# A change to a kernel

A Trainium2 kernel in raw Bass. Each change is traced through the code before it is run; then its result is given, and at the end why.

## The inputs

From the reference program:

~~~python
D_MODEL = 1024
BATCH = 1
SEQ = 512
DEPTH = 2
HEAD_DIM = 64
N_ATTN_HEADS = 8
N_IDX_HEADS = 4
IDX_DIM = 64
TOPK_MAX = 256
POOL_WINDOWS = (2, 4, 8, 16)
N_POOL_GROUPS = 4
POOL_GROUP_DIM = 64
N_MEM_HEADS = 4
N_MEM = 256
D_FF = 2816
Q_BLOCK = 128
EPS = 1e-6
ATTN_W = N_ATTN_HEADS * HEAD_DIM
POOL_W = N_POOL_GROUPS * POOL_GROUP_DIM
MEM_W = N_MEM_HEADS * HEAD_DIM
D_MIX = ATTN_W + POOL_W + MEM_W
IN_SIZES = (ATTN_W, ATTN_W, ATTN_W, N_IDX_HEADS * IDX_DIM, IDX_DIM, N_IDX_HEADS, POOL_W, MEM_W)
IN_OFFSETS = tuple(sum(IN_SIZES[:i + 1]) for i in range(len(IN_SIZES) - 1))
D_IN = sum(IN_SIZES)
kernel_name = "hybrid_dsa_pool_memory_macaron"
_drawn_inputs = setup_inputs
def setup_inputs(seed: int = 0) -> dict:
    key = jax.random.key(seed)
    ks = jax.random.split(key, 24)
    f32 = jnp.float32
    def nrm(k, shape, fan_in):
        return jax.random.normal(k, shape, f32) * (fan_in ** -0.5)
    def gain(k, shape):
        return 1.0 + 0.02 * jax.random.normal(k, shape, f32)
    return {
        "x": jax.random.normal(ks[0], (BATCH, SEQ, D_MODEL), f32),
        "mem": jax.random.normal(ks[1], (BATCH, N_MEM, D_MODEL), f32),
        "ffn1_norm": gain(ks[2], (DEPTH, D_MODEL)),
        "ffn1_gate": nrm(ks[3], (DEPTH, D_MODEL, D_FF), D_MODEL),
        "ffn1_up": nrm(ks[4], (DEPTH, D_MODEL, D_FF), D_MODEL),
        "ffn1_down": nrm(ks[5], (DEPTH, D_FF, D_MODEL), D_FF),
        "mix_norm": gain(ks[6], (DEPTH, D_MODEL)),
        "mem_norm": gain(ks[7], (DEPTH, D_MODEL)),
        "w_in": nrm(ks[8], (DEPTH, D_MODEL, D_IN), D_MODEL),
        "q_norm": gain(ks[9], (DEPTH, HEAD_DIM)),
        "k_norm": gain(ks[10], (DEPTH, HEAD_DIM)),
        "w_pool": nrm(ks[11], (DEPTH, N_POOL_GROUPS, POOL_GROUP_DIM, POOL_GROUP_DIM), POOL_GROUP_DIM),
        "pool_scale": gain(ks[12], (DEPTH, POOL_W)),
        "w_mem_kv": nrm(ks[13], (DEPTH, D_MODEL, 2 * MEM_W), D_MODEL),
        "mq_norm": gain(ks[14], (DEPTH, HEAD_DIM)),
        "mk_norm": gain(ks[15], (DEPTH, HEAD_DIM)),
        "w_out": nrm(ks[16], (DEPTH, D_MIX, D_MODEL), D_MIX),
        "ffn2_norm": gain(ks[17], (DEPTH, D_MODEL)),
        "ffn2_gate": nrm(ks[18], (DEPTH, D_MODEL, D_FF), D_MODEL),
        "ffn2_up": nrm(ks[19], (DEPTH, D_MODEL, D_FF), D_MODEL),
        "ffn2_down": nrm(ks[20], (DEPTH, D_FF, D_MODEL), D_FF),
    }
def setup_inputs(seed=0):
    import zlib
    import numpy as np
    out = dict(_drawn_inputs(seed))
    spreads = {}
    factors = {'ffn1_norm': 3.304,
     'mix_norm': 2.688,
     'mem_norm': 8.0,
     'q_norm': 8.0,
     'k_norm': 8.0,
     'pool_scale': 4.439,
     'mq_norm': 8.0,
     'mk_norm': 8.0,
     'ffn2_norm': 4.679}
    for name, (base, spread) in spreads.items():
        noise = np.random.default_rng([zlib.crc32(name.encode()), seed]).standard_normal(out[name].shape)
        drawn = base * np.exp(spread * noise) if base else spread * noise
        out[name] = __import__('jax').numpy.asarray(drawn.astype(out[name].dtype))
    for name, factor in factors.items():
        out[name] = (out[name] * factor).astype(out[name].dtype)
    return out
~~~

## The kernel

This version passes the check below. Parts that the changes do not touch are left out, as marked.

~~~python
import concourse.bass as bass
from concourse import mybir
P = 128
D = 1024
T = 512
LAYERS = 2
HD = 64
HEADS = 8
IDX_HEADS = 4
MEM_HEADS = 4
MEM = 256
FF = 2816
TOPK = min(256, T // 4)
WINDOWS = (2, 4, 8, 16)
EPS = 1e-6
DC = D // P
TT = T // P
MT = MEM // P
FC = FF // P
SLOT = DC * P
RING = 4
MIX_SLOTS = (("iq", 2), ("ik", 1), ("iw", 1), ("av", 4), ("aq", 4), ("ak", 4), ("mq", 2), ("pu", 2),
             ("mk", 2), ("mv", 2), ("out", 8))
FFN_SLOTS = 2 * FC + FC
MIX_BASE = {}
# ... lines 26 to 29 left out
FFN_BASE = (0, _at)
SLOTS = _at + FFN_SLOTS
assert SLOTS % RING == 0
G_FFN1, G_MIX, G_FFN2, G_MEM = 0, DC, 2 * DC, 3 * DC
G_Q, G_K, G_MQ, G_MK, G_POOL = (4 * DC + i for i in range(5))
PARAMS = 4 * DC + 4 + 2
ZT = HEADS // 2 * 2 + MEM_HEADS // 2
NORMED = ZT + MEM_HEADS // 2
Z_ROWS = 2 * ZT
MK_ROW = 32
MK_ROWS = 2 * (NORMED - ZT)
NROW = MK_ROW + MK_ROWS
C_ID = 0
C_ONES = C_ID + P
C_BLOCK = C_ONES + P
C_CAUSAL = C_BLOCK + P
C_SEL = C_CAUSAL + T
C_SEL_MK = C_SEL + ZT * Z_ROWS
C_INV = C_SEL_MK + (NORMED - ZT) * MK_ROWS
C_INVW = C_INV + 2 * 16
C_EPS = C_INVW + 2
CONSTS = C_EPS + 1
X_PARTS = 4
NEG = -1e30
TAKEN = -3e38
ROUNDS = TOPK // 8
FIRST_ROUNDS = ROUNDS - ZT
UNITS_PER_TILE = HEADS + MEM_HEADS
UNITS = TT * UNITS_PER_TILE
POOL_UNITS = (28, 31)
LAG = 3
OUT_ROUND_UNITS = (9, 11, 21, 23)
OUT_ORDER = [4, 5, 0, 1, 2, 3, 6, 7]
FILL = {UNITS - 1: 0, UNITS: 1, UNITS + 1: 4, UNITS + LAG - 1: 2, UNITS + LAG: 3}
ORDER = [0, 1, 2, 3, 4, 5, 6, 7, 8, 9, "mk"]
NORM_ORDER = [0, 4, 1, 5, 2, 6, 3, 7, 8, 9, 10, 11]
NORM_EARLY = 8
POOL_CHAIN = 14
ROUND_CHAIN = 2 * (TT - 1)
DVE_CHAIN = 104
def build(nc, x_t, mem_t, weights, pool_w, params, consts, spreads, out):
    f32, f32r = mybir.dt.float32, mybir.dt.float32r
    ALU, ACT = mybir.AluOpType, mybir.ActivationFunctionType
    ds = bass.ds
    base = -(-nc.sbuf_base // 64) * 64
    tile_b = T * 4
    def place(name, cols, at, dt=f32, parts=P):
        return nc.alloc_sbuf_tensor_at(name, [parts, cols], dt, offset=at)
    cursor = [base]
    def new(name, cols, dt=f32, parts=P):
        at = cursor[0]
        cursor[0] += -(-cols * 4 // 64) * 64
        return place(name, cols, at, dt, parts)
    x = new("x", DC * T)
    h_at = cursor[0]
    h_hi = new("h_hi", DC * T, f32r)
    h_lo = new("h_lo", DC * T, f32r)
    raw = new("raw", RING * SLOT)
    w_hi = new("w_hi", RING * SLOT, f32r)
    w_lo = new("w_lo", RING * SLOT, f32r)
    a_hi_at = cursor[0]
    a_hi = new("a_hi", FC * T, f32r)
    a_lo_at = cursor[0]
    a_lo = new("a_lo", FC * T, f32r)
    r = new("r", T)
    t1 = new("t1", 2 * T)
    t2 = new("t2", 2 * T)
    const = new("const", CONSTS)
    par = new("par", LAYERS * PARAMS)
    wpool = new("wpool", 2 * P)
    cols = new("cols", TT + TT * IDX_HEADS)
    rmem_col = new("rmem_col", MT)
    spread = new("spread", NORMED * P, f32r, NROW)
    assert cursor[0] <= nc.sbuf_usable_end, cursor[0]
    y_hi, y_lo = a_hi, a_lo
# ... lines 105 to 141 left out
    bank = [nc.alloc_psum_tensor(f"bank{i}", [P, 512], f32) for i in range(8)]
    logit_bank = [bank[0], bank[1], bank[4]]
    def chunk(t, j, n=T, size=None):
        return t[:, j * n:j * n + (size or n)]
    def con(at, n=1, parts=P):
        return const[0:parts, at:at + n]
    def sem(name):
        return nc.alloc_semaphore(name)
    w_loaded = [sem(f"w_loaded{i}") for i in range(RING)]
    w_hi_done = sem("w_hi_done")
    w_ready = sem("w_ready")
    slot_done = sem("slot_done")
    acc_done = sem("acc_done")
# ... lines 155 to 160 left out
    x_new = sem("x_new")
    hi_ready = sem("hi_ready")
# ... lines 163 to 209 left out
    ypool_lo = sem("ypool_lo")
# ... lines 211 to 219 left out
    y_ready = sem("y_ready")
# ... lines 221 to 224 left out
    ACC = 7
    ACC_BASE = (0, FC * ACC, FC * ACC + 8 * ACC)
    ACC_LAYER = ACC * (2 * FC + 8)
    def unit(n):
        s, h = divmod(n, UNITS_PER_TILE)
        i = TT - 1 - s
        is_mem = h >= HEADS
        return i, (h - HEADS if is_mem else h), is_mem, (MT if is_mem else i + 1)
    def group_end(g):
        s, is_mem = divmod(g, 2)
        return s * UNITS_PER_TILE + (UNITS_PER_TILE if is_mem else HEADS)
    group_after = {group_end(g): g for g in range(2 * TT)}
    def y_bank(g):
        return bank[6 if g % 2 else 5]
    def spread_bank(k):
        return bank[k % 3 if k < NORM_EARLY else (7, 6)[k % 2]]
    def query_tile(g):
        return TT - 1 - g // 2
    passed = sem("passed")
    def wait_apart(eng, s, value):
        eng.wait_ge(s, value)
        eng.sem_inc(passed, 1)
    def on_vector(n):
        return n % 2 == 1
    def group_start(g):
        return group_end(g) - (MEM_HEADS if g % 2 else HEADS)
    def copy_pt(eng, copy, l, n):
        blocks = unit(n)[3]
        eng.wait_ge(ptp_done, l * UNITS + (n + 1))
        if n >= 2:
            eng.wait_ge(pv_done, l * UNITS + (n - 1))
        copy(pt[n % 2][:, 0:blocks * P], bank[2 + n % 2][:, 0:blocks * P])\
            .then_inc(pt_ready[n % 2], 1)
    def head_rms(j):
        return (slice(0, Z_ROWS), T) if j < ZT else (slice(MK_ROW, NROW), MEM)
    with nc.Block() as block:
        @block.sync
        def _(sp):
            def load(n, pos, first=False):
                if not first:
                    sp.wait_ge(w_ready, n + (1 - RING))
                src = weights[ds(n, 1), :, :].rearrange("a p n -> (a p) n")
                sp.dma_start(raw[:, pos * SLOT:(pos + 1) * SLOT], src).then_inc(w_loaded[pos], 16)
# ... lines 268 to 280 left out
            for pos in range(RING):
                sp.wait_ge(w_loaded[pos], 16 * (LAYERS * SLOTS // RING + 1))
            for j in range(DC):
                sp.wait_ge(x_new, 3 * DC * LAYERS + j + 1)
# ... lines 285 to 287 left out
        def _(pool):
            G = nc.gpsimd
            steps = [0]
            def rest(l, n):
                pos = n[1] % RING
                s = slice(pos * SLOT, (pos + 1) * SLOT)
                pool.wait_ge(w_hi_done, l * SLOTS + n[0] + (n[1] + 1))
                G.tensor_tensor(out=w_lo[:, s], in0=raw[:, s], in1=w_hi[:, s].bitcast(f32),
                                op=ALU.subtract).then_inc(w_ready, 1)
            def step(l, ins):
                steps[0] += 1
                ins.then_inc(pool_chain, 1)
                pool.wait_ge(pool_chain, l * POOL_CHAIN + steps[0])
# ... lines 301 to 304 left out
                    def shifted_sum(p0, dst, src, by):
                        G.tensor_tensor(out=dst[p0:P, by:T], in0=src[p0:P, by:T],
                                        in1=src[p0:P, 0:T - by], op=ALU.add)
                        step(l, G.tensor_copy(dst[p0:P, 0:by], src[p0:P, 0:by]))
# ... lines 309 to 324 left out
            ahead = MIX_BASE["out"]
            with pool.Fori(0, LAYERS) as l:
                with pool.Fori(0, ahead // RING) as i:
                    for pos in range(RING):
                        rest(l, (i * RING, pos))
                for n in range(ahead // RING * RING, ahead):
                    rest(l, (0, n))
                for k, j in enumerate(NORM_ORDER):
                    t = chunk(z, j) if j < ZT else chunk(mk, j - ZT, MEM)
                    pool.wait_ge(zhi_ready, l * NORMED + (k + 1))
                    G.tensor_tensor(out=zn_lo[j], in0=t, in1=zn_hi[j].bitcast(f32),
# ... lines 336 to 338 left out
                for n in range(ahead, first):
                    rest(l, (0, n))
                with pool.Fori(0, (SLOTS - first) // RING) as i:
                    for pos in range(RING):
                        rest(l, (i * RING, first + pos))
            assert steps[0] == POOL_CHAIN, steps[0]
        @block.tensor
        def _(pe):
            def mm(out_, lhsT, rhs, start=True, stop=True):
                return nc.tensor.matmul(out_, lhsT, rhs, start=start, stop=stop, skip_group_check=True)
            def passes(out_, w, act, start, stop):
                (whi, wlo), (ahi, alo) = w, act
                mm(out_, whi, ahi, start, False)
                mm(out_, whi, alo, False, False)
                return mm(out_, wlo, ahi, False, stop)
            def weight(pos, at, n=P):
                s = slice(pos * SLOT + at, pos * SLOT + at + n)
                return w_hi[:, s], w_lo[:, s]
            def pair(hi, lo, at, n=T):
                return hi[:, at:at + n], lo[:, at:at + n]
            def project_first(l, ph, n):
                for i in range(2):
                    pe.wait_ge(w_ready, l * SLOTS + (n + i + 1))
                    for part in range(2):
                        for k in range(DC):
                            if i == 0 and part == 0:
                                pe.wait_ge(hi_ready, (l * 3 + ph) * DC + (k + 1))
                            mm(bank[i][:, :], weight((n + i) % RING, k * P)[part], chunk(h_hi, k),
                               part == 0 and k == 0, False)
                for i in range(2):
                    for k in range(DC):
                        if i == 0:
                            pe.wait_ge(lo_ready, (l * 3 + ph) * DC + (k + 1))
                        last = mm(bank[i][:, :], weight((n + i) % RING, k * P)[0], chunk(h_lo, k),
                                  False, k == DC - 1)
                    last.then_inc(slot_done, 1)
            def project(l, n, to, hi, lo, width=T):
                pe.wait_ge(w_ready, l * SLOTS + (n + 1))
                for k in range(DC):
                    last = passes(to, weight(n % RING, k * P), pair(hi, lo, k * width, width),
                                  k == 0, k == DC - 1)
                last.then_inc(slot_done, 1)
            def token_sums(l, ph):
                pe.wait_ge(consts_loaded, 16)
                pe.wait_ge(ssq_ready, l * 3 + (ph + 1))
                mm(bank[4][:, :], con(C_ONES, P), chunk(sq, 0)).then_inc(sum_done, 1)
            def accumulate(pos, hi, lo, start, stop, banks=range(DC), at=0):
                for i, j in enumerate(banks):
                    last = passes(bank[j][:, :], weight(pos, j * P), (hi, lo), start, stop)
                    if at + i < ACC:
                        last.then_inc(acc_done, 1)
                    else:
                        last.then_inc(slot_done, 1)
            def ffn(l, e):
                ph, ffn_at = 2 * e, FFN_BASE[e]
                def gate_up(f, half):
                    n = ffn_at + 2 * half
                    pe.wait_ge(gu_free, (l * 2 + e) * FC + (f + (half + 1)))
                    at = l * SLOTS + ffn_at + f * 2 + 2 * half
                    for up in range(2):
                        pos = (n + up) % RING
                        pe.wait_ge(w_ready, at + (up + 1))
                        for k in range(DC):
                            last = passes(bank[2 * half + up][:, :], weight(pos, k * P),
                                          pair(h_hi, h_lo, k * T), k == 0, k == DC - 1)
                        last.then_inc(slot_done, 1)
                pe.wait_ge(gu_free, (l * 2 + e) * FC + 1)
                project_first(l, ph, ffn_at)
                token_sums(l, ph)
                gate_up(0, 1)
                with pe.Fori(1, FC // 2) as i:
                    gate_up(i * 2, 0)
                    gate_up(i * 2, 1)
                down_at = ffn_at + 2 * FC
                def down(f, off, start=False, stop=False, **part):
                    at = l * SLOTS + down_at + f + off
                    pe.wait_ge(w_ready, at + 1)
                    pe.wait_ge(a_lo_ready, (l * 2 + e) * FC + (f + (off + 1)))
                    fo = f * T + off * T
                    pos = (down_at + off + (f if isinstance(f, int) else 0)) % RING
                    accumulate(pos, a_hi[:, ds(fo, T)], a_lo[:, ds(fo, T)], start, stop, **part)
                pe.wait_ge(rms_ready, l * 3 + (ph + 1))
                down(0, 0, start=True, banks=range(4, DC))
                pe.wait_ge(gu_free, (l * 2 + e) * FC + (FC + 2))
                down(0, 0, start=True, banks=range(4), at=4)
                down(0, 1)
                with pe.Fori(0, (FC - 2) // RING - 1) as i:
                    for off in range(RING):
                        down(i * RING, 2 + off)
                for off in range(RING):
                    down(FC - RING, off, stop=off == RING - 1)
            def mix(l):
                def at(name, i=0):
                    return MIX_BASE[name] + i
                def heads_sum(j):
                    pe.wait_ge(zsq_ready, l * (ZT + 1) + (j + 1))
                    if ORDER[j] == "mk":
                        for i in range(2):
                            last = mm(bank[6][MK_ROW:NROW, 0:MEM],
                                      con(C_SEL_MK + i * MK_ROWS, MK_ROWS),
                                      t1[:, (j % 2) * T + i * MEM:(j % 2) * T + (i + 1) * MEM],
                                      i == 0, i == 1)
                    else:
                        last = mm(bank[6][0:Z_ROWS, :], con(C_SEL + ORDER[j] * Z_ROWS, Z_ROWS),
                                  chunk(t1, j % 2), j == 0, j == ZT - 1)
                    last.then_inc(zsum_done, 1)
# ... lines 445 to 449 left out
                def project_v(s):
                    n = at("av", s)
                    pe.wait_ge(w_ready, l * SLOTS + (n + 1))
                    for half in range(2):
                        k = 2 * s + half
                        whi, wlo = weight(n % RING, half * T, T)
                        for i in range(TT):
                            hhi, hlo = pair(h_hi, h_lo, k * T + i * P, P)
                            last = passes(bank[4 + i][:, :], (hhi, hlo), (whi, wlo),
                                          k == 0, k == DC - 1)
                    last.then_inc(slot_done, 1)
# ... lines 461 to 484 left out
                pe.wait_ge(mssq_ready, l + 1)
                mm(bank[2][:, 0:MEM], con(C_ONES, P), sq[:, 0:MEM]).then_inc(msum_done, 1)
                def project_z(t, name, i):
                    if t < 6:
                        pe.wait_ge(relu_ready, (l + 1) * 12)
                    elif t == 6:
                        pe.wait_ge(mrms_ready, l + 1)
                    elif t == 7:
                        pe.wait_ge(cols_ready, l + 1)
                    else:
                        pe.wait_ge(proj_ready, l * 17 + (t - 3))
                    project(l, at(name, i), bank[t % 4][:, :], h_hi, h_lo)
# ... lines 497 to 516 left out
                def spread_rms(k):
# ... lines 518 to 527 left out
                    elif k == NORM_EARLY + 1:
                        pe.wait_ge(hrms_ready, (l + 1) * 2)
                    else:
                        pe.wait_ge(zn_ready, l * NORMED + (k - 1))
                    if j == ZT:
                        pe.wait_ge(hr_lo_ready, l * 2 + 2)
                    rows, n = head_rms(j)
                    to = spread_bank(k)[:, 0:n]
                    mm(to, spread[rows, j * P:(j + 1) * P], hr_hi[rows, 0:n], True, False)
                    mm(to, spread[rows, j * P:(j + 1) * P], hr_lo[rows, 0:n], False, True)\
                        .then_inc(spread_done, 1)
                spread_rms(0)
# ... lines 540 to 547 left out
                spread_rms(6)
                pe.wait_ge(w_ready, l * SLOTS + (at("mv") + 2))
                for i in range(MT):
                    for k in range(DC):
                        s, q = divmod(k, 4)
                        last = passes(bank[5][:, i * MEM:(i + 1) * MEM],
                                      pair(m_hi, m_lo, k * MEM + i * P, P),
                                      weight(at("mv", s) % RING, q * MEM, MEM), k == 0, k == DC - 1)
                        if i == MT - 1 and q == 3:
                            last.then_inc(slot_done, 1)
                    if i == 0:
                        spread_rms(7)
                        heads_sum(10)
                pools_after = max(g for n, g in group_after.items() if n + 2 < POOL_UNITS[0])
                def pool_map(i):
                    pe.wait_ge(pool_w_loaded, (l + 1) * 16)
                    pe.wait_ge(pooled_ready, l * 2 + (i + 1))
                    if i == 0:
                        pe.wait_ge(rt_ready, l * 2 * TT + (pools_after + 1))
                    else:
                        pe.wait_ge(ypool_lo, l * 2 + 1)
                    mm(bank[7][:, :], chunk(wpool, i, P),
                       chunk(u, i)).then_inc(pool_done, 1)
                pe.wait_ge(zn_ready, l * NORMED + NORM_EARLY)
                pe.wait_ge(proj_ready, (l + 1) * 17)
                def out_chunk(k, banks=range(DC), done=0):
                    n, c = at("out", k), OUT_ORDER[k]
                    if done < ACC:
                        pe.wait_ge(w_ready, l * SLOTS + (n + 1))
                    accumulate(n % RING, chunk(y_hi, c), chunk(y_lo, c), k == 0, k == DC - 1,
                               banks, done)
                def fill(b):
                    if b == 0:
                        pe.wait_ge(ypool_lo, (l + 1) * 2)
                    if b in (0, 1, 4):
                        pe.wait_ge(lm_ready, l * UNITS + (UNITS - 2 + (0, 1, 4).index(b)))
                    else:
                        pe.wait_ge(pt_ready[b % 2], (l + 1) * (UNITS // 2))
                    at_fill = list(FILL.values()).index(b)
                    out_chunk(0, [b], at_fill)
                    out_chunk(1, [b], at_fill)
                def logits(n):
                    i, h, is_mem, blocks = unit(n)
                    if n >= 3:
                        pe.wait_ge(lm_ready, l * UNITS + (n - 2))
                    p0, j = HD * (h % 2), h // 2
                    qt, kt = (8 + j, 10 + j) if is_mem else (j, 4 + j)
                    if i == TT - 1:
                        pe.wait_ge(zlo_ready, l * NORMED + (NORM_ORDER.index(kt) + 1))
                    q = [t[qt][p0:p0 + HD, i * P:(i + 1) * P] for t in (zn_hi, zn_lo)]
                    k = [t[kt][p0:p0 + HD, 0:blocks * P] for t in (zn_hi, zn_lo)]
                    passes(logit_bank[n % 3][:, 0:blocks * P], q, k, True, True)\
                        .then_inc(logit_done, 1)
                def transpose_p(n):
                    i, h, is_mem, blocks = unit(n)
                    pe.wait_ge(p_ready, l * UNITS + (n + 1))
                    if n >= 2:
                        pe.wait_ge(pt_ready[n % 2], l * (UNITS // 2) + n // 2)
                    for b in range(blocks):
                        last = nc.tensor.transpose(bank[2 + n % 2][:, b * P:(b + 1) * P],
                                                   prob[n % 4][:, b * P:(b + 1) * P], con(C_ID, P))
                    last.then_inc(ptp_done, 1)
                def times_v(n):
                    i, h, is_mem, blocks = unit(n)
                    pe.wait_ge(pt_ready[n % 2], l * (UNITS // 2) + (n // 2 + 1))
                    g = 2 * (TT - 1 - i) + is_mem
                    if h == 0 and g >= 2:
                        pe.wait_ge(y_ready, l * 2 * TT + (g - 1))
                    if n == 0:
                        pe.wait_ge(mv_ready, (l + 1) * MT)
                    if g == 1 and h == 0:
                        pe.wait_ge(zn_ready, (l + 1) * NORMED)
                    p0, j = HD * (h % 2), h // 2
                    for b in range(blocks):
                        val = mv[:, b * MEM + h * HD:b * MEM + (h + 1) * HD] if is_mem else \
                            v[:, b * T + h * HD:b * T + (h + 1) * HD]
                        last = mm(y_bank(g)[p0:p0 + HD, j * P:(j + 1) * P], val,
                                  pt[n % 2][:, b * P:(b + 1) * P], b == 0, b == blocks - 1)
                    last.then_inc(pv_done, 1)
                def spread_sums(g):
                    pe.wait_ge(rinv_ready, l * 2 * TT + (g + 1))
                    if g >= 1:
                        pe.wait_ge(rt_ready, l * 2 * TT + g)
                    if g > pools_after:
                        pe.wait_ge(ypool_lo, (l + 1) * 2)
                    for at_n in range(group_start(g), group_end(g)):
                        j, h = divmod(at_n - group_start(g), 2)
                        last = mm(bank[7][h * HD:(h + 1) * HD, j * P:(j + 1) * P],
                                  rinv[:, at_n:at_n + 1].broadcast_to([P, HD]), con(C_ID, P))
                    last.then_inc(rt_done, 1)
                for n in range(UNITS + LAG + 1):
                    if n in POOL_UNITS:
                        pool_map(POOL_UNITS.index(n))
                    if n < UNITS:
                        logits(n)
                    if NORM_EARLY + n < NORMED:
                        spread_rms(NORM_EARLY + n)
                    if n - 2 in group_after:
                        spread_sums(group_after[n - 2])
                    if 0 <= n - LAG < UNITS:
# ... lines 648 to 661 left out
                    out_chunk(k)
            pe.sem_inc(slot_done, RING)
            with pe.Fori(0, LAYERS) as l:
                ffn(l, 0)
                mix(l)
                ffn(l, 1)
        @block.scalar
        def _(act):
            def prepare(l, ph, gain, last_slot):
                for j in range(DC):
                    act.wait_ge(x_new, (l * 3 + ph) * DC + (j + 1))
                    nc.scalar.activation(chunk(h_hi, j), chunk(x, j), ACT.Copy,
                                         scale=par[:, ds(l * PARAMS + (gain + j), 1)])\
                        .then_inc(hi_ready, 1)
                if ph == 0:
                    for n in range(2 - RING, -1):
                        round_ahead(l, n)
                round_ahead(l, last_slot)
                for half in range(2):
                    s = slice(half * 4 * T, (half + 1) * 4 * T)
                    nc.scalar.activation(sq[:, s], x[:, s], ACT.Square).then_inc(sq_ready, 1)
            def root(l, ph):
                act.wait_ge(consts_loaded, 16)
                act.wait_ge(sum_done, l * 3 + (ph + 1))
                nc.scalar.activation(r[:, :], bank[4][:, :], ACT.Sqrt, bias=con(C_EPS),
                                     scale=1.0 / D).then_inc(rms_ready, 1)
            def round_ahead(l, n, off=0):
                pos = (n + RING) % RING
                s = slice(pos * SLOT, (pos + 1) * SLOT)
                act.wait_ge(slot_done, l * SLOTS + off + (n + RING + 1))
                act.wait_ge(w_loaded[pos], 16 * (SLOTS // RING) * l + off * (16 // RING)
                            + 16 * ((n + RING) // RING + 1))
                nc.scalar.activation(w_hi[:, s], raw[:, s], ACT.Copy).then_inc(w_hi_done, 1)
            def ffn(l, e):
                at = FFN_BASE[e]
                prepare(l, 2 * e, (G_FFN1, G_FFN2)[e], at - 1)
                root(l, 2 * e)
                with act.Fori(0, FC // 2) as i:
                    f = i * 2
                    for half in range(2):
                        done = (l * 2 + e) * FC + f + (half + 1)
                        g = chunk(t1, half)
                        round_ahead(l, at + 2 * half, f * 2)
                        act.wait_ge(gate_ready, done)
                        nc.scalar.activation(g, g, ACT.Silu).then_inc(silu_ready, 1)
                        round_ahead(l, at + 2 * half + 1, f * 2)
                        act.wait_ge(prod_ready, done)
                        nc.scalar.activation(a_hi[:, ds(f * T + half * T, T)], chunk(t2, half),
                                             ACT.Copy).then_inc(a_hi_ready, 1)
                down = at + 2 * FC
                with act.Fori(0, (FC - 1) // RING) as i:
                    for off in range(RING):
                        round_ahead(l, down + off, i * RING)
                if e == 0:
                    for n in range((FC - 1) // RING * RING, FC - 1):
                        round_ahead(l, down + n)
            def mix(l):
                prepare(l, 1, G_MIX, MIX_BASE["iq"] - 1)
                round_ahead(l, MIX_BASE["iq"])
                act.dma_start(mem[:, :], mem_t[:, :]).then_inc(mem_loaded, 16)
                act.dma_start(wpool[:, :], pool_w[ds(l, 1), :, :].rearrange("a p n -> (a p) n"))\
                    .then_inc(pool_w_loaded, 16)
                act.dma_start(spread_in[:, :], spreads[:, :]).then_inc(spread_loaded, 16)
                round_ahead(l, MIX_BASE["iq"] + 1)
                root(l, 1)
                act.wait_ge(mem_loaded, (l + 1) * 16)
                for j in range(DC):
                    s = slice(j * MEM, (j + 1) * MEM)
                    nc.scalar.activation(m_hi[:, s], mem[:, s], ACT.Copy,
                                         scale=par[:, ds(l * PARAMS + (G_MEM + j), 1)])\
                        .then_inc(m_hi_ready, 1)
                round_ahead(l, MIX_BASE["ik"])
                nc.scalar.activation(sq[:, 0:DC * MEM], mem[:, :], ACT.Square).then_inc(msq_ready, 1)
                for j in range(3):
                    act.wait_ge(proj_ready, l * 17 + (j + 1))
                    nc.scalar.activation(chunk(idx_hi, j), chunk(idx, j), ACT.Copy)\
                        .then_inc(idx_hi_ready, 1)
                round_ahead(l, MIX_BASE["iw"])
                round_ahead(l, MIX_BASE["av"])
                round_ahead(l, MIX_BASE["av"] + 1)
                n = 0
                for i in range(1, TT):
# ... lines 744 to 751 left out
                act.wait_ge(spread_loaded, (l + 1) * 16)
                nc.scalar.activation(spread[:, :], spread_in[:, :], ACT.Copy).then_inc(spread_ready, 1)
                round_ahead(l, MIX_BASE["av"] + 2)
                round_ahead(l, MIX_BASE["av"] + 3)
                act.wait_ge(msum_done, l + 1)
                nc.scalar.activation(rmem[:, :], bank[2][:, 0:MEM], ACT.Sqrt, bias=con(C_EPS),
# ... lines 758 to 762 left out
                def squares(j):
                    act.wait_ge(proj_ready, l * 17 + (5 + j if j < ZT else 17))
                    if j >= 2:
                        act.wait_ge(zsum_done, l * (ZT + 1) + (j - 1))
                    src = mk[:, :] if ORDER[j] == "mk" else chunk(z, ORDER[j])
                    nc.scalar.activation(chunk(t1, j % 2), src, ACT.Square).then_inc(zsq_ready, 1)
                def split_hi(k):
                    j = NORM_ORDER[k]
                    act.wait_ge(zn_ready, l * NORMED + (k + 1))
                    t = chunk(z, j) if j < ZT else chunk(mk, j - ZT, MEM)
                    nc.scalar.activation(zn_hi[j], t, ACT.Copy).then_inc(zhi_ready, 1)
                def head_root(stage):
                    rows, n = head_rms(stage * ZT)
                    act.wait_ge(zsum_done, l * (ZT + 1) + (ZT + stage))
                    nc.scalar.activation(hrms[rows, 0:n], bank[6][rows, 0:n], ACT.Sqrt,
                                         bias=const[rows, C_EPS:C_EPS + 1],
                                         scale=1.0 / HD).then_inc(hrms_ready, 1)
                def head_hi(stage):
                    rows, n = head_rms(stage * ZT)
                    act.wait_ge(hinv_ready, l * 2 + (stage + 1))
                    nc.scalar.activation(hr_hi[rows, 0:n], hrms[rows, 0:n], ACT.Copy)\
                        .then_inc(hr_hi_ready, 1)
                for j in range(ZT):
                    round_ahead(l, MIX_BASE["aq"] + j)
                    squares(j)
                round_ahead(l, MIX_BASE["pu"])
                head_root(0)
                head_hi(0)
                round_ahead(l, MIX_BASE["pu"] + 1)
                for k in range(5):
                    split_hi(k)
                squares(ZT)
                for k in range(5, NORM_EARLY):
                    split_hi(k)
                head_root(1)
                act.wait_ge(slot_done, l * SLOTS + (RING + MIX_BASE["mv"] + 2))
                act.wait_ge(mcols_ready, l + 1)
                for i in range(MT):
                    nc.scalar.activation(chunk(mv, i, MEM), chunk(bank[5], i, MEM), ACT.Copy,
                                         scale=rmem_col[:, i:i + 1]).then_inc(mv_ready, 1)
                head_hi(1)
                def pool_hi(i):
                    act.wait_ge(pool_done, l * 2 + (i + 1))
                    nc.scalar.activation(chunk(y_hi, 4 + i), bank[7][:, :], ACT.Copy,
                                         scale=par[:, ds(l * PARAMS + (G_POOL + i), 1)])\
                        .then_inc(ypool_hi, 1)
                def act_copy(to, src):
                    return nc.scalar.activation(to, src, ACT.Copy)
                def exps(n):
                    i, h, is_mem, blocks = unit(n)
                    act.wait_ge(lm_ready, l * UNITS + (n + 1))
                    if n >= 4:
                        act.wait_ge(ptp_done, l * UNITS + (n - 3))
                    nc.scalar.activation(prob[n % 4][:, 0:blocks * P], chunk(t2, n % 2, T, blocks * P),
                                         ACT.Exp, bias=negmax[:, n:n + 1], scale=-1.0,
                                         accum_out=rowsum[:, n:n + 1]).then_inc(p_ready, 1)
                def copy_rt(g):
                    act.wait_ge(rt_done, l * 2 * TT + (g + 1))
                    if g >= 1:
                        act.wait_ge(y_ready, l * 2 * TT + g)
                    c = (group_end(g) - group_start(g)) // 2 * P
                    nc.scalar.activation(rt[:, 0:c], bank[7][:, 0:c], ACT.Copy).then_inc(rt_ready, 1)
                def split_y(g):
                    i, is_mem = query_tile(g), g % 2
                    n = 2 if is_mem else 4
                    y = y_hi[:, (6 if is_mem else 0) * T:(8 if is_mem else 4) * T]
                    act.wait_ge(y_ready, l * 2 * TT + (g + 1))
                    nc.scalar.activation(y.rearrange("p (c t) -> p c t", t=T)[:, :, i * P:(i + 1) * P],
                                         yt[:, 0:n * P].rearrange("p (c t) -> p c t", t=P),
                                         ACT.Copy).then_inc(yt_hi, 1)
                for n in range(UNITS + LAG + 2):
                    if 0 <= n - LAG < UNITS and not on_vector(n - LAG):
                        copy_pt(act, act_copy, l, n - LAG)
                    if n < UNITS:
                        exps(n)
                    if NORM_EARLY + n < NORMED:
                        split_hi(NORM_EARLY + n)
                    if n in OUT_ROUND_UNITS:
                        round_ahead(l, MIX_BASE["out"] - RING + OUT_ROUND_UNITS.index(n))
                    if n - 1 in POOL_UNITS:
                        pool_hi(POOL_UNITS.index(n - 1))
                    if n - 2 in group_after:
                        copy_rt(group_after[n - 2])
                    if n - LAG - 1 in group_after:
                        split_y(group_after[n - LAG - 1])
                for k in range(DC - 1):
                    round_ahead(l, MIX_BASE["out"] + k)
            act.wait_ge(params_loaded, 16)
            round_ahead(0, -RING)
            round_ahead(0, 1 - RING)
            with act.Fori(0, LAYERS) as l:
                ffn(l, 0)
                mix(l)
                ffn(l, 1)
        @block.vector
        def _(dve):
            V = nc.vector
            links = [0]
            def link(l, ins):
                links[0] += 1
                ins.then_inc(dve_chain, 1)
                dve.wait_ge(dve_chain, l * DVE_CHAIN + links[0])
            def prepare(l, ph, gain):
                for j in range(DC):
                    dve.wait_ge(hi_ready, (l * 3 + ph) * DC + (j + 1))
                    V.scalar_tensor_tensor(out=chunk(h_lo, j), in0=chunk(x, j),
                                           scalar=par[:, ds(l * PARAMS + (gain + j), 1)],
                                           in1=chunk(h_hi, j).bitcast(f32), op0=ALU.mult,
                                           op1=ALU.subtract).then_inc(lo_ready, 1)
                dve.wait_ge(sq_ready, (l * 3 + ph) * 2 + 2)
                for half in (4 * T, 2 * T):
                    link(l, V.tensor_tensor(out=sq[:, 0:half], in0=sq[:, 0:half],
                                            in1=sq[:, half:2 * half], op=ALU.add))
                V.tensor_tensor(out=sq[:, 0:T], in0=sq[:, 0:T], in1=sq[:, T:2 * T],
                                op=ALU.add).then_inc(ssq_ready, 1)
            def invert(l, ph):
                dve.wait_ge(rms_ready, l * 3 + (ph + 1))
                V.reciprocal(r[:, :], r[:, :]).then_inc(r_ready, 1)
                wait_apart(dve, r_ready, l * 3 + (ph + 1))
            def update(l, ph, acc_at, slot_at, scale):
                for j in range(DC):
                    if j < ACC:
                        dve.wait_ge(acc_done, l * ACC_LAYER + (acc_at + j + 1))
                    else:
                        dve.wait_ge(slot_done, l * SLOTS + (RING + slot_at))
                    V.scalar_tensor_tensor(out=chunk(x, j), in0=bank[j][:, :], scalar=scale,
                                           in1=chunk(x, j), op0=ALU.mult, op1=ALU.add)\
                        .then_inc(x_new, 1)
            def ffn(l, e):
                ph = 2 * e
                prepare(l, ph, (G_FFN1, G_FFN2)[e])
                invert(l, ph)
                with dve.Fori(0, FC // 2) as i:
                    f = i * 2
                    for half in range(2):
                        done = (l * 2 + e) * FC + f + (half + 1)
                        slot = l * SLOTS + f * 2 + (RING + FFN_BASE[e] + 2 * half)
                        g, h = chunk(t1, half), chunk(t2, half)
                        dve.wait_ge(slot_done, slot + 1)
                        V.tensor_tensor(out=g, in0=bank[2 * half][:, :], in1=r[:, :],
                                        op=ALU.mult).then_inc(gate_ready, 1)
                        dve.wait_ge(slot_done, slot + 2)
                        V.tensor_tensor(out=h, in0=bank[2 * half + 1][:, :], in1=r[:, :],
                                        op=ALU.mult).then_inc(gu_free, 1)
                        dve.wait_ge(gu_free, done + 2)
                        dve.wait_ge(silu_ready, done)
                        V.tensor_tensor(out=h, in0=g, in1=h, op=ALU.mult).then_inc(prod_ready, 1)
                        dve.wait_ge(a_hi_ready, done)
                        V.tensor_tensor(out=a_lo[:, ds(f * T + half * T, T)], in0=h,
                                        in1=a_hi[:, ds(f * T + half * T, T)].bitcast(f32),
                                        op=ALU.subtract).then_inc(a_lo_ready, 1)
                update(l, ph, ACC_BASE[2 * e] + ACC * (FC - 1), FFN_BASE[e] + FFN_SLOTS, 0.5)
            def mix(l):
                prepare(l, 1, G_MIX)
                invert(l, 1)
                def evacuate(j, slot, out_, in_, rr):
                    dve.wait_ge(slot_done, l * SLOTS + (RING + slot + 1))
                    V.tensor_tensor(out=out_, in0=in_, in1=rr, op=ALU.mult).then_inc(proj_ready, 1)
                for j in range(3):
# ... lines 922 to 957 left out
                def take_largest(before):
                    tiles = [(score[:, score_at[i]:score_at[i] + (i + 1) * P],
                              top8[:, 8 * i:8 * (i + 1)]) for i in range(TT - 1, 0, -1)]
                    for k, (s, top) in enumerate(tiles):
                        wait_apart(dve, dve_chain, before + (k - len(tiles) + 1))
                        V.max(top, s).then_inc(dve_chain, 1)
                    for k, (s, top) in enumerate(tiles):
                        wait_apart(dve, dve_chain, before + (k + 1))
                        V.match_replace(s, top, s, TAKEN).then_inc(dve_chain, 1)
# ... lines 967 to 981 left out
                def head_inverse(stage):
                    rows, n = head_rms(stage * ZT)
                    dve.wait_ge(hrms_ready, l * 2 + (stage + 1))
                    V.reciprocal(hrms[rows, 0:n], hrms[rows, 0:n]).then_inc(hinv_ready, 1)
                def head_lo(stage):
                    rows, n = head_rms(stage * ZT)
                    dve.wait_ge(hr_hi_ready, l * 2 + (stage + 1))
                    V.tensor_tensor(out=hr_lo[rows, 0:n], in0=hrms[rows, 0:n],
                                    in1=hr_hi[rows, 0:n].bitcast(f32),
                                    op=ALU.subtract).then_inc(hr_lo_ready, 1)
                def normalise(k):
                    j = NORM_ORDER[k]
                    gain = ([G_Q] * 4 + [G_K] * 4 + [G_MQ] * 2 + [G_MK] * 2)[j]
                    dve.wait_ge(spread_done, l * NORMED + (k + 1))
                    t = chunk(z, j) if j < ZT else chunk(mk, j - ZT, MEM)
                    V.scalar_tensor_tensor(out=t, in0=t, scalar=par[:, ds(l * PARAMS + gain, 1)],
                                           in1=spread_bank(k)[:, 0:head_rms(j)[1]], op0=ALU.mult,
                                           op1=ALU.mult).then_inc(zn_ready, 1)
# ... lines 1000 to 1005 left out
                for k in range(5):
                    normalise(k)
                dve.wait_ge(slot_done, l * SLOTS + (RING + MIX_BASE["mk"] + 2))
                dve.wait_ge(rmem_ready, l + 1)
                for i in range(2):
                    last = V.tensor_tensor(out=chunk(mk, i, MEM), in0=chunk(bank[4], i, MEM),
                                           in1=rmem[:, :], op=ALU.mult)
                last.then_inc(proj_ready, 1)
                for k in range(5, NORM_EARLY):
                    normalise(k)
                head_inverse(1)
                head_lo(1)
                dve.wait_ge(bias_ready, l + 1)
                def pool_lo(i):
                    dve.wait_ge(ypool_hi, l * 2 + (i + 1))
                    V.scalar_tensor_tensor(out=chunk(y_lo, 4 + i), in0=bank[7][:, :],
                                           scalar=par[:, ds(l * PARAMS + (G_POOL + i), 1)],
                                           in1=chunk(y_hi, 4 + i).bitcast(f32), op0=ALU.mult,
                                           op1=ALU.subtract).then_inc(ypool_lo, 1)
                def mask_and_max(n):
                    i, h, is_mem, blocks = unit(n)
                    if is_mem:
                        bias = con(C_CAUSAL, MEM)
                    elif i == 0:
                        bias = con(C_CAUSAL + T - P, P)
                    else:
                        bias = score[:, score_at[i]:score_at[i] + blocks * P]
                    if n >= 2:
                        dve.wait_ge(p_ready, l * UNITS + (n - 1))
                    wait_apart(dve, logit_done, l * UNITS + (n + 1))
                    V.tensor_tensor_reduce(out=chunk(t2, n % 2, T, blocks * P),
# ... lines 1037 to 1039 left out
                def invert_sums(g):
                    units = slice(group_start(g), group_end(g))
                    dve.wait_ge(p_ready, l * UNITS + group_end(g))
                    V.reciprocal(rinv[:, units], rowsum[:, units]).then_inc(rinv_ready, 1)
                def over_sums(g):
                    dve.wait_ge(pv_done, l * UNITS + group_end(g))
                    dve.wait_ge(rt_ready, l * 2 * TT + (g + 1))
                    if g >= 1:
                        dve.wait_ge(yt_lo, l * 2 * TT + g)
                    c = (group_end(g) - group_start(g)) // 2 * P
                    V.tensor_tensor(out=yt[:, 0:c], in0=y_bank(g)[:, 0:c], in1=rt[:, 0:c],
                                    op=ALU.mult).then_inc(y_ready, 1)
                def split_y(g):
                    i, is_mem = query_tile(g), g % 2
                    n = 2 if is_mem else 4
                    lo, hi = (t[:, (6 if is_mem else 0) * T:(8 if is_mem else 4) * T]
                              .rearrange("p (c t) -> p c t", t=T)[:, :, i * P:(i + 1) * P]
                              for t in (y_lo, y_hi))
                    dve.wait_ge(yt_hi, l * 2 * TT + (g + 1))
                    V.tensor_tensor(out=lo, in0=yt[:, 0:n * P].rearrange("p (c t) -> p c t", t=P),
                                    in1=hi.bitcast(f32), op=ALU.subtract).then_inc(yt_lo, 1)
                for n in range(UNITS + LAG + 3):
                    if n < UNITS:
                        mask_and_max(n)
                    if 0 <= n - LAG < UNITS and on_vector(n - LAG):
                        copy_pt(dve, V.tensor_copy, l, n - LAG)
                    if n in group_after:
# ... lines 1067 to 1107 left out
def _spread():
    import numpy as np
    c = np.zeros((NROW, NORMED * P), np.float32)
    for head in range(2 * NORMED):
        row = head if head < Z_ROWS else MK_ROW + head - Z_ROWS
        c[row, head * HD:(head + 1) * HD] = 1
    return c
def _by_output(w, n):
    return w.reshape(DC, P, n, P).transpose(2, 1, 0, 3).reshape(n, P, SLOT)
def _weight_stream(a, l):
    import numpy as np
    def ffn(gate, up, down):
        gu = np.stack([_by_output(gate, FC), _by_output(up, FC)], 1).reshape(2 * FC, P, SLOT)
        return [gu, down.reshape(FC, P, SLOT)]
    def by_tokens(w, chunks):
        return w.reshape(DC // chunks, chunks, P, -1).transpose(0, 2, 1, 3).reshape(-1, P, SLOT)
# ... lines 1124 to 1135 left out
def kernel(**inputs):
# ... lines 1137 to 1140 left out
    def transposed(m):
        return m.reshape(-1, DC, P).transpose(2, 1, 0).reshape(P, -1)
# ... lines 1143 to 1165 left out
    for name, v in data.items():
        arrays[name] = np.ascontiguousarray(v)
        args.append(nc.dram_tensor(name, arrays[name].shape, mybir.dt.from_np(arrays[name].dtype),
                                   kind="ExternalInput").ap())
    out = nc.dram_tensor("out_t", (P, DC * T), mybir.dt.float32, kind="ExternalOutput").ap()
# ... lines 1171 to 1175 left out
~~~

## The check

Each version is built for the chip and then run in the instruction-level simulator with its race detector on. The run must end, and the outputs must be finite and agree with the reference within bounds. A version can fail by a data race, a semaphore race, a deadlock, NaN or inf, wrong values, a read of memory that it has not written, or a refusal by the build. The simulator fills memory that was never written with NaN and refuses most reads of bytes that still belong to an earlier tile.

## Change 1, to the kernel above

~~~diff
--- before.py
+++ after.py
@@ -56,7 +56,7 @@
 FIRST_ROUNDS = ROUNDS - ZT
 UNITS_PER_TILE = HEADS + MEM_HEADS
 UNITS = TT * UNITS_PER_TILE
-POOL_UNITS = (28, 31)
+POOL_UNITS = (29, 31)
 LAG = 3
 OUT_ROUND_UNITS = (9, 11, 21, 23)
 OUT_ORDER = [4, 5, 0, 1, 2, 3, 6, 7]
@@ -357,14 +357,30 @@
             def pair(hi, lo, at, n=T):
                 return hi[:, at:at + n], lo[:, at:at + n]
             def project_first(l, ph, n):
-                for i in range(2):
-                    pe.wait_ge(w_ready, l * SLOTS + (n + i + 1))
-                    for part in range(2):
-                        for k in range(DC):
-                            if i == 0 and part == 0:
-                                pe.wait_ge(hi_ready, (l * 3 + ph) * DC + (k + 1))
-                            mm(bank[i][:, :], weight((n + i) % RING, k * P)[part], chunk(h_hi, k),
-                               part == 0 and k == 0, False)
+                def with_hi(i, k, part):
+                    mm(bank[i][:, :], weight((n + i) % RING, k * P)[part], chunk(h_hi, k),
+                       part == 0 and k == 0, False)
+                def rounded(k):
+                    pe.wait_ge(hi_ready, (l * 3 + ph) * DC + (k + 1))
+                if ph == 0:
+                    pe.wait_ge(w_hi_done, l * SLOTS + (n + 1))
+                    for k in range(DC):
+                        rounded(k)
+                        with_hi(0, k, 0)
+                        if k == 0:
+                            pe.wait_ge(w_ready, l * SLOTS + (n + 1))
+                        with_hi(0, k, 1)
+                    pe.wait_ge(w_ready, l * SLOTS + (n + 2))
+                    for k in range(DC):
+                        for part in range(2):
+                            with_hi(1, k, part)
+                else:
+                    pe.wait_ge(w_ready, l * SLOTS + (n + 2))
+                    for k in range(DC):
+                        rounded(k)
+                        for i in range(2):
+                            for part in range(2):
+                                with_hi(i, k, part)
                 for i in range(2):
                     for k in range(DC):
                         if i == 0:
@@ -565,8 +581,8 @@
                     if i == 0:
                         pe.wait_ge(rt_ready, l * 2 * TT + (pools_after + 1))
                     else:
-                        pe.wait_ge(ypool_lo, l * 2 + 1)
-                    mm(bank[7][:, :], chunk(wpool, i, P),
+                        pe.wait_ge(y_ready, l * 2 * TT + (pools_after + 1))
+                    mm(bank[7 - i][:, :], chunk(wpool, i, P),
                        chunk(u, i)).then_inc(pool_done, 1)
                 pe.wait_ge(zn_ready, l * NORMED + NORM_EARLY)
                 pe.wait_ge(proj_ready, (l + 1) * 17)
@@ -613,6 +629,8 @@
                     g = 2 * (TT - 1 - i) + is_mem
                     if h == 0 and g >= 2:
                         pe.wait_ge(y_ready, l * 2 * TT + (g - 1))
+                    if h == 0 and g > pools_after and is_mem:
+                        pe.wait_ge(ypool_lo, (l + 1) * 2)
                     if n == 0:
                         pe.wait_ge(mv_ready, (l + 1) * MT)
                     if g == 1 and h == 0:
@@ -629,7 +647,7 @@
                     if g >= 1:
                         pe.wait_ge(rt_ready, l * 2 * TT + g)
                     if g > pools_after:
-                        pe.wait_ge(ypool_lo, (l + 1) * 2)
+                        pe.wait_ge(ypool_lo, l * 2 + 1)
                     for at_n in range(group_start(g), group_end(g)):
                         j, h = divmod(at_n - group_start(g), 2)
                         last = mm(bank[7][h * HD:(h + 1) * HD, j * P:(j + 1) * P],
@@ -674,7 +692,7 @@
                                          scale=par[:, ds(l * PARAMS + (gain + j), 1)])\
                         .then_inc(hi_ready, 1)
                 if ph == 0:
-                    for n in range(2 - RING, -1):
+                    for n in range(1 - RING, -1):
                         round_ahead(l, n)
                 round_ahead(l, last_slot)
                 for half in range(2):
@@ -709,12 +727,12 @@
                         nc.scalar.activation(a_hi[:, ds(f * T + half * T, T)], chunk(t2, half),
                                              ACT.Copy).then_inc(a_hi_ready, 1)
                 down = at + 2 * FC
-                with act.Fori(0, (FC - 1) // RING) as i:
+                rounds = (FC - RING) // RING
+                with act.Fori(0, rounds) as i:
                     for off in range(RING):
                         round_ahead(l, down + off, i * RING)
-                if e == 0:
-                    for n in range((FC - 1) // RING * RING, FC - 1):
-                        round_ahead(l, down + n)
+                for n in range(rounds * RING, FC - 1 if e == 0 else FC - RING + 1):
+                    round_ahead(l, down + n)
             def mix(l):
                 prepare(l, 1, G_MIX, MIX_BASE["iq"] - 1)
                 round_ahead(l, MIX_BASE["iq"])
@@ -803,7 +821,7 @@
                 head_hi(1)
                 def pool_hi(i):
                     act.wait_ge(pool_done, l * 2 + (i + 1))
-                    nc.scalar.activation(chunk(y_hi, 4 + i), bank[7][:, :], ACT.Copy,
+                    nc.scalar.activation(chunk(y_hi, 4 + i), bank[7 - i][:, :], ACT.Copy,
                                          scale=par[:, ds(l * PARAMS + (G_POOL + i), 1)])\
                         .then_inc(ypool_hi, 1)
                 def act_copy(to, src):
@@ -849,7 +867,6 @@
                     round_ahead(l, MIX_BASE["out"] + k)
             act.wait_ge(params_loaded, 16)
             round_ahead(0, -RING)
-            round_ahead(0, 1 - RING)
             with act.Fori(0, LAYERS) as l:
                 ffn(l, 0)
                 mix(l)
@@ -1018,7 +1035,7 @@
                 dve.wait_ge(bias_ready, l + 1)
                 def pool_lo(i):
                     dve.wait_ge(ypool_hi, l * 2 + (i + 1))
-                    V.scalar_tensor_tensor(out=chunk(y_lo, 4 + i), in0=bank[7][:, :],
+                    V.scalar_tensor_tensor(out=chunk(y_lo, 4 + i), in0=bank[7 - i][:, :],
                                            scalar=par[:, ds(l * PARAMS + (G_POOL + i), 1)],
                                            in1=chunk(y_hi, 4 + i).bitcast(f32), op0=ALU.mult,
                                            op1=ALU.subtract).then_inc(ypool_lo, 1)
~~~

### Trace

1. The diff, hunk by hunk.
 - `POOL_UNITS` goes from (28, 31) to (29, 31), which moves `pool_map(0)`, `pool_hi(0)` and `pool_lo(0)`.
 - `project_first` is rewritten. It touches bank 0, bank 1, `h_hi`, `w_hi`, `w_lo`, `w_hi_done`, `w_ready` and `hi_ready`. Phase 0 and phases 1 and 2 get different loops.
 - `pool_map(1)` moves from bank 7 to bank 6 and waits on `y_ready` in place of `ypool_lo`.
 - `times_v` gains a wait on `ypool_lo` for memory groups after `pools_after`.
 - `spread_sums` waits for `ypool_lo` at `l * 2 + 1` rather than `(l + 1) * 2`.
 - ACT `prepare` in phase 0 rounds n = -3, -2 rather than -2 alone.
 - The tail of ACT `ffn` is split differently between its loop and straight code.
 - `pool_hi` reads `bank[7 - i]`.
 - `round_ahead(0, 1 - RING)` before the layer loop is removed.
 - `pool_lo` reads `bank[7 - i]`.

2. `POOL_UNITS`. Group ends are 8, 12, 20, 24, 32, 36, 44, 48. `pools_after` takes n + 2 < 29: 24 + 2 = 26 qualifies and 32 + 2 = 34 does not, so it is still 3. Act reaches `pool_hi` at n = 30 and 32, after PE's maps at 29 and 31. The DVE call site of `pool_lo` lies in the left-out lines.

3. ACT rounding counts. `round_ahead(l, n)` fills slot n + 4. For e = 0, `rounds = 18 // 4 = 4`, so 16 calls in the loop, then n = 16..20, which makes 21. The old code made 20 + 1 = 21. With `down` = 44 the last fills slot 68, and `prepare` with 65 fills slot 69. No slot is skipped.
 For e = 1 the tail is n = 16, 17, 18, filling down+20, down+21 and down+22, the last being slot 0 of the next layer. `prepare` in phase 0 then makes -3, -2 and -1, for slots 1, 2 and 3. For layer 0, `round_ahead(0, -RING)` fills slot 0 and the same three follow. Every slot is rounded once, in order.
 After the last layer one spare slot is rounded instead of two. `round_ahead` itself waits on `w_loaded` for that spare load before it copies, so the raw bytes are there. This closes.

4. Does phase 0 of `project_first` stall or read too early? `pe.wait_ge(w_hi_done, l * SLOTS + (n + 1))` with n = 0 needs slot 0's `w_hi`, which ACT makes before `prepare`. Part 1 reads `w_lo`, and before its first use stands `pe.wait_ge(w_ready, l * SLOTS + (n + 1))`. Slot 1 is rounded only after all eight `hi_ready` increments, and PE needs it only after `rounded(7)`. ACT waits there on `slot_done` l*SLOTS + 2, already met by the old slots or by `pe.sem_inc(slot_done, RING)`. No cycle. The start flag falls on part 0, k 0 only, so each bank is cleared once per group.
 Bank 0 is first written after `hi_ready` +1, thus after the update of chunk 0. Bank 1 is first written after `hi_ready` +8, thus after all updates. Phase 0 closes.

5. Bank 6 in `pool_map(1)`, PE trip 31. Its last use was group 3 (`y_bank(3)` is bank 6), read by `over_sums(3)`, whose increment takes `y_ready` to l*8 + 4. The new wait is `l * 2 * TT + (pools_after + 1)` = l*8 + 4, exactly that. Group 4 accumulates in bank 5, so units 24..31 do not touch bank 6. Group 5 starts with `times_v(32)` at trip 36, with the new wait on `ypool_lo` (l+1)*2, which follows `pool_lo(1)`, which in turn follows `pool_hi(1)`. Bank 6 is ordered on both sides.

6. Bank 7. `pool_map(0)` still waits for `rt_ready` l*8 + 4, the copy of group 3. `spread_sums(4)` at trip 34 waits for `ypool_lo` l*2 + 1, so `pool_lo(0)` has read bank 7, and `pool_hi(0)` before it through `ypool_hi`. The second map no longer uses bank 7, so one increment is enough. The semaphore is raised only by DVE in order. The output chunks read `y_lo` chunks 4 and 5 only after `fill(0)` waits for (l+1)*2. This closes.

7. The `else` arm of `project_first`, phases 1 and 2:
 `pe.wait_ge(w_ready, l * SLOTS + (n + 2))`, then for k: `rounded(k)`, then `for i in range(2)`, both parts. First trip, k = 0: PE waits for `hi_ready` (l*3 + ph)*8 + 1, writes bank 0 twice, then writes bank 1 with start set. Question: who last read bank 1, and is that read over?
 The reader is `update(j=1)` of the previous phase: `V.scalar_tensor_tensor(out=chunk(x, j), in0=bank[j][:, :], ...)` with `.then_inc(x_new, 1)`. Its completion takes `x_new` to base + 2. `hi_ready` base + 1 comes from ACT's j = 0 copy, which waited only for `x_new` base + 1. That covers bank 0's reader and not bank 1's.

8. Can another wait order the two for phase 2, where the callers are printed? Before `project_first` stands `pe.wait_ge(gu_free, (l * 2 + e) * FC + 1)`. DVE's `dve.wait_ge(gu_free, done + 2)` shows an offset of two on that count, so after ffn 1 it already stands at (l*2+1)*FC + 2. This wait is met long before the mix update.
 `w_ready` for FFN slot 1 depends on ACT's `round_ahead(l, MIX_BASE["out"] + 5)`, which needs `slot_done` for output slot 5 and the load of that weight. ACT issues it before `prepare`. The Pool `rest` depends on `w_hi_done` only. Neither carries the update of bank 1. PE's own order covers its earlier accumulation in bank 1, not DVE's read of it.

9. What the machine does. DVE finishes update 0 and starts update 1 on bank 1. At the same time ACT copies chunk 0 and raises `hi_ready`; PE then runs two matmuls on bank 0 and begins on bank 1. Both paths start from the same `x_new` increment and nothing joins them. The Trainium skill's PSUM page says that a PE write and a VectorE read of one bank and quadrant at once raise a collision error rather than stalling, and that PSUM must be guarded by semaphore. If PE came first, chunk 1 of `x` would take the new projection instead of the residual sum. In the old order bank 1 was written only after i = 0 had waited for `hi_ready` +8.

10. Phase 1 uses the same arm after ffn 1's update. Its call site in `mix` is left out, so an extra wait there cannot be excluded. Phase 2's call site is printed in full and has none, so the finding does not rest on phase 1.

11. Weighing. The rounding schedule, the phase 0 path and the bank 6 and bank 7 pooling changes all close, with no cycle and no ambiguous semaphore. The fault is bank 1 in the `else` arm: PE's first write at k = 0 is unordered with DVE's read in `update(j=1)`, certain in phase 2 of each layer whatever the timing. Wrong values would only be a consequence on an unlucky schedule. The forecast is a data race on PSUM bank 1.

Verdict before the run: it fails with a data race (chance of passing: 6 in 100).

### Result

The version failed with a data race.

~~~text
PsumBankConflict: PSUM bank conflict (core 0): PE WRITE(bank1) and the earlier DVE READ(bank1) both use PSUM bank 1, partitions 0-31, and nothing orders them: the earlier instruction is DVE instruction #102 and engine PE is only synchronized with DVE instructions through #101.
Prior Instruction I-5273 : DVE TensorScalarPtr wait:S[acc_done]>=R[DVE_tmp_5270] out=[dt.float32@x_49_set+512:[[4096, 128], [1, 512]]] in=[dt.float32@bank1_set:[[512, 128], [1, 512]], 0.5, dt.float32@x_49_set+512:[[4096, 128], [1, 512]]] op0=AluOpType.mult reverse0=False op1=AluOpType.add reverse1=False apply_transpose=False is_tensor_scalar_addr=False is_scalar_tensor_tensor=True is_tensor_tensor_scan=False negate_second_output=False  update:S[x_new]++1
Current Instruction I-1065 :  PE Matmult out=[dt.float32@bank1_set:[[512, 128], [1, 512]]] in=[dt.float32r@h_hi_50_set:[[4096, 128], [1, 512]], dt.float32r@w_hi_53_set+3072:[[4096, 128], [1, 128]]] start_tensor_calc=True stop_tensor_calc=False tile_size=(128, 128) tile_position=(0, 0) 
~~~

## Trying a fix

Steps 7 and 9 found this. DVE #102 is `update(j=1)` after ffn 1 in layer 0 (8 + 3 + 1 + 88 + 2), so the conflict is step 10's phase 1. `hi_ready` +1 carries DVE only through #101; bank 1 needs +2 in the shared `else` arm.

~~~diff
--- before.py
+++ after.py
@@ -380,4 +380,6 @@
                         rounded(k)
                         for i in range(2):
+                            if i == 1 and k == 0:
+                                rounded(1)
                             for part in range(2):
                                 with_hi(i, k, part)
~~~

The second `hi_ready` comes from the ACT copy that waited for the `x_new` increment of `update(j=1)`, so DVE's read of bank 1 is over before PE writes it, in phases 1 and 2. No count changes. That copy does not need the new matmuls, so no cycle arises. The remaining risk is a second fault in the moved pooling steps, whose DVE call sites are left out. Chance of passing: 90 in 100.

The patched version passed the check.

The run confirms that the added wait orders bank 1 in the simulator; the patched version was not run on a chip. It cures the fault: `rounded(1)` stands before the first write of bank 1 only, so PE's k = 0 matmuls on bank 0 may still overlap `update(j=1)`. No part of the change is given up. No run tested the rounding or pooling hunks alone.

## Why change 1 failed

The rule that decides the case is that a PE write to a PSUM bank must be ordered after the read of that bank by another engine. It comes from the message, and the Trainium skill's PSUM page says that a PE write and a VectorE read of one bank and quadrant at once raise an error and may return wrong data. A run on the chip could end either way (not run). Before the change, bank 1 came after all eight `hi_ready` waits of i = 0.

The trace in hindsight. The forecast of a data race on PSUM bank 1 was right, and step 7 decided it. The stress fell on another phase, though. Step 10 left phase 1 open because its call site in `mix` is left out, and step 11 called the fault certain in phase 2; the message shows phase 1 of the same arm. Phase 2 is likely the same, but the failing run did not show it, and the `update` call that ends `mix` is also among left-out lines, which step 8 did not say. Step 9 is loose about the value: `update` computes `scale` times the bank plus `chunk(x, j)`, so chunk 1 of `x` would still hold its old value, with scaled products of the new group added where the old output belongs. The result settles the doubt of step 10: no left-out wait orders phase 1. The closings of steps 3 to 6 fit the patched version, which keeps those changes and passes.

To carry over. When a loop nest over PSUM banks is interchanged so that a second bank is written on the first trip, recheck that the waits ahead of each bank's first write cover the last reader of that bank, not only the first bank's.
